# HGRN2 score levels: both token halves of a head packed into one product per level, the second half in reversed token order

A Trainium2 kernel in raw Bass, reviewed for correctness before it was run.

## The reference

~~~python
import jax, jax.numpy as jnp
from jax import lax
import numpy as np
D_MODEL = 1024
BATCH = 1
SEQ = 256
DEPTH = 2
D_A = 512
CONV_WIDTH = 3
H_B = 4
DK_B = 128
DV_B = 128
D_BK = H_B * DK_B
D_BV = H_B * DV_B
HGRN_CHUNK = 16
G_C = 4
GC_CH = 128
D_C = G_C * GC_CH
SGU_CHUNK = 128
D_FF = 2816
N_EXPERTS = 8
TOP_K = 2
D_FF_EXPERT = 2816
N_DENSE = (DEPTH + 1) // 2
N_MOE = DEPTH // 2
N_IN = 3 * D_A + 2 * D_BK + 2 * D_BV + 2 * D_C + 3 * D_MODEL
EPS = 1e-6
LB_FLOOR = 1e-30
kernel_name = "hybrid_conv_hgrn2_gmlp_moe_adaln"
def rmsnorm(x, w):
    xf = x.astype(jnp.float32)
    y = xf * lax.rsqrt(jnp.mean(xf * xf, axis=-1, keepdims=True) + EPS)
    return (y * w.astype(jnp.float32)).astype(x.dtype)
def short_conv_mixer(gate_b, gate_c, h, conv_w):
    z = gate_c * h
    seq = z.shape[1]
    zp = jnp.pad(z, ((0, 0), (CONV_WIDTH - 1, 0), (0, 0)))
    y = conv_w[0] * zp[:, CONV_WIDTH - 1:CONV_WIDTH - 1 + seq]
    for k in range(1, CONV_WIDTH):
        y = y + conv_w[k] * zp[:, CONV_WIDTH - 1 - k:CONV_WIDTH - 1 - k + seq]
    return gate_b * y
def hgrn2_mixer(q, f_raw, i, g, lb, norm_w):
    bsz, seq, _ = q.shape
    nc = seq // HGRN_CHUNK
    f32 = jnp.float32
    fr = f_raw.astype(f32)
    lb = lb.astype(f32)
    log_f = jnp.logaddexp(jnp.log(jnp.maximum(lb, LB_FLOOR)), jnp.log1p(-lb) + jax.nn.log_sigmoid(fr))
    k = (1.0 - lb) * jax.nn.sigmoid(-fr)
    qf = jax.nn.silu(q.astype(f32))
    v = i.astype(f32)
    def to_chunks(t, d):
        return t.reshape(bsz, nc, HGRN_CHUNK, H_B, d).transpose(1, 0, 3, 2, 4)
    xs = (to_chunks(qf, DK_B), to_chunks(k, DK_B), to_chunks(v, DV_B), to_chunks(log_f, DK_B))
    causal = jnp.tril(jnp.ones((HGRN_CHUNK, HGRN_CHUNK), dtype=bool))[:, :, None]
    def chunk_step(state, inp):
        qc, kc, vc, lc = inp
        b = jnp.cumsum(lc, axis=2)
        diff = b[:, :, :, None, :] - b[:, :, None, :, :]
        decay = jnp.where(causal, jnp.exp(jnp.where(causal, diff, 0.0)), 0.0)
        scores = jnp.einsum('bhtd,bhsd,bhtsd->bhts', qc, kc, decay)
        o = (jnp.einsum('bhts,bhsv->bhtv', scores, vc)
             + jnp.einsum('bhtd,bhdv->bhtv', qc * jnp.exp(b), state))
        b_last = b[:, :, -1:, :]
        new_state = (jnp.exp(b_last[:, :, 0, :])[..., None] * state
                     + jnp.einsum('bhsd,bhsv->bhdv', kc * jnp.exp(b_last - b), vc))
        return new_state, o
    state0 = jnp.zeros((bsz, H_B, DK_B, DV_B), f32)
    _, o = lax.scan(chunk_step, state0, xs)
    o = o.transpose(1, 0, 3, 2, 4).reshape(bsz, seq, H_B, DV_B)
    o = o * lax.rsqrt(jnp.mean(o * o, axis=-1, keepdims=True) + EPS) * norm_w.astype(f32).reshape(H_B, DV_B)
    o = o.reshape(bsz, seq, D_BV) * jax.nn.silu(g.astype(f32))
    return o.astype(q.dtype)
def chunked_sgu(u, v, norm_w, w_s, b_s):
    bsz, seq, _ = u.shape
    v = rmsnorm(v, norm_w)
    vg = v.reshape(bsz, seq // SGU_CHUNK, SGU_CHUNK, G_C, GC_CH)
    tril = jnp.tril(jnp.ones((SGU_CHUNK, SGU_CHUNK), dtype=w_s.dtype))
    mixed = jnp.einsum('gts,bnsgc->bntgc', w_s * tril, vg) + b_s.T[None, None, :, :, None]
    return u * mixed.reshape(bsz, seq, D_C)
def hybrid_mixer(h, lb, w_in, conv_w, hgrn_norm_w, sgu_norm_w, sgu_w, sgu_b, w_br_a, w_br_b, w_br_c, w_o):
    sizes = (D_A, D_A, D_A, D_BK, D_BK, D_BV, D_BV, D_C, D_C, D_MODEL, D_MODEL, D_MODEL)
    split_idx = np.cumsum(sizes)[:-1].tolist()
    proj = h @ w_in
    (a_b, a_c, a_h, b_q, b_f, b_i, b_g, c_u, c_v, gate_a, gate_b, gate_c) = jnp.split(proj, split_idx, axis=-1)
    y_a = short_conv_mixer(a_b, a_c, a_h, conv_w) @ w_br_a
    y_b = hgrn2_mixer(b_q, b_f, b_i, b_g, lb, hgrn_norm_w) @ w_br_b
    y_c = chunked_sgu(c_u, c_v, sgu_norm_w, sgu_w, sgu_b) @ w_br_c
    merged = jax.nn.sigmoid(gate_a) * y_a + jax.nn.sigmoid(gate_b) * y_b + jax.nn.sigmoid(gate_c) * y_c
    return merged @ w_o
def swiglu(h, w1, w3, w2):
    return (jax.nn.silu(h @ w1) * (h @ w3)) @ w2
def moe_swiglu(h, router_w, router_b, w1, w3, w2):
    logits = (h @ router_w).astype(jnp.float32) + router_b.astype(jnp.float32)
    top_v, top_i = lax.top_k(logits, TOP_K)
    top_p = jax.nn.softmax(top_v, axis=-1)
    gates = jnp.sum(jax.nn.one_hot(top_i, N_EXPERTS, dtype=jnp.float32) * top_p[..., None], axis=-2)
    gates = gates.astype(h.dtype)
    out = jnp.zeros_like(h)
    for e in range(N_EXPERTS):
        out = out + gates[..., e:e + 1] * swiglu(h, w1[e], w3[e], w2[e])
    return out
def setup_inputs(seed: int = 0) -> dict:
    key = jax.random.key(seed)
    ks = jax.random.split(key, 32)
    f32 = jnp.float32
    def nrm(k, shape, scale):
        return jax.random.normal(k, shape, f32) * scale
    return {
        "x": nrm(ks[0], (BATCH, SEQ, D_MODEL), 1.0),
        "c": nrm(ks[1], (BATCH, D_MODEL), 1.0),
        "ada_w": nrm(ks[2], (DEPTH, D_MODEL, 6 * D_MODEL), D_MODEL ** -0.5),
        "ada_b": nrm(ks[3], (DEPTH, 6 * D_MODEL), 0.02),
        "norm_mix_w": 1.0 + nrm(ks[4], (DEPTH, D_MODEL), 0.02),
        "norm_ffn_w": 1.0 + nrm(ks[5], (DEPTH, D_MODEL), 0.02),
        "w_in": nrm(ks[6], (DEPTH, D_MODEL, N_IN), D_MODEL ** -0.5),
        "conv_w": nrm(ks[7], (DEPTH, CONV_WIDTH, D_A), CONV_WIDTH ** -0.5),
        "hgrn_lb_logits": nrm(ks[8], (DEPTH, D_BK), 0.5),
        "hgrn_norm_w": 1.0 + nrm(ks[9], (DEPTH, D_BV), 0.02),
        "sgu_norm_w": 1.0 + nrm(ks[10], (DEPTH, D_C), 0.02),
        "sgu_w": nrm(ks[11], (DEPTH, G_C, SGU_CHUNK, SGU_CHUNK), SGU_CHUNK ** -0.5),
        "sgu_b": 1.0 + nrm(ks[12], (DEPTH, G_C, SGU_CHUNK), 0.1),
        "w_br_a": nrm(ks[13], (DEPTH, D_A, D_MODEL), D_A ** -0.5),
        "w_br_b": nrm(ks[14], (DEPTH, D_BV, D_MODEL), D_BV ** -0.5),
        "w_br_c": nrm(ks[15], (DEPTH, D_C, D_MODEL), D_C ** -0.5),
        "w_o": nrm(ks[16], (DEPTH, D_MODEL, D_MODEL), D_MODEL ** -0.5),
        "ffn_w1": nrm(ks[17], (N_DENSE, D_MODEL, D_FF), D_MODEL ** -0.5),
        "ffn_w3": nrm(ks[18], (N_DENSE, D_MODEL, D_FF), D_MODEL ** -0.5),
        "ffn_w2": nrm(ks[19], (N_DENSE, D_FF, D_MODEL), D_FF ** -0.5),
        "moe_router_w": nrm(ks[20], (N_MOE, D_MODEL, N_EXPERTS), D_MODEL ** -0.5),
        "moe_router_b": nrm(ks[21], (N_MOE, N_EXPERTS), 0.01),
        "moe_w1": nrm(ks[22], (N_MOE, N_EXPERTS, D_MODEL, D_FF_EXPERT), D_MODEL ** -0.5),
        "moe_w3": nrm(ks[23], (N_MOE, N_EXPERTS, D_MODEL, D_FF_EXPERT), D_MODEL ** -0.5),
        "moe_w2": nrm(ks[24], (N_MOE, N_EXPERTS, D_FF_EXPERT, D_MODEL), D_FF_EXPERT ** -0.5),
        "final_norm_w": 1.0 + nrm(ks[25], (D_MODEL,), 0.02),
    }
def reference(x, c, ada_w, ada_b, norm_mix_w, norm_ffn_w, w_in, conv_w, hgrn_lb_logits, hgrn_norm_w,
              sgu_norm_w, sgu_w, sgu_b, w_br_a, w_br_b, w_br_c, w_o, ffn_w1, ffn_w3, ffn_w2,
              moe_router_w, moe_router_b, moe_w1, moe_w3, moe_w2, final_norm_w):
    p = jax.nn.softmax(hgrn_lb_logits.astype(jnp.float32), axis=0)
    lb_all = jnp.clip(jnp.cumsum(p, axis=0) - p[0:1], 0.0, 1.0)
    c_act = jax.nn.silu(c)
    for l in range(DEPTH):
        mod = (c_act @ ada_w[l] + ada_b[l])[:, None, :]
        sh1, sc1, g1, sh2, sc2, g2 = jnp.split(mod, 6, axis=-1)
        h = rmsnorm(x, norm_mix_w[l]) * (1.0 + sc1) + sh1
        x = x + g1 * hybrid_mixer(h, lb_all[l], w_in[l], conv_w[l], hgrn_norm_w[l], sgu_norm_w[l], sgu_w[l],
                                  sgu_b[l], w_br_a[l], w_br_b[l], w_br_c[l], w_o[l])
        h = rmsnorm(x, norm_ffn_w[l]) * (1.0 + sc2) + sh2
        j = l // 2
        if l % 2 == 0:
            ffn = swiglu(h, ffn_w1[j], ffn_w3[j], ffn_w2[j])
        else:
            ffn = moe_swiglu(h, moe_router_w[j], moe_router_b[j], moe_w1[j], moe_w3[j], moe_w2[j])
        x = x + g2 * ffn
    return rmsnorm(x, final_norm_w)
_drawn_inputs = setup_inputs
def setup_inputs(seed=0):
    import zlib
    import numpy as np
    out = dict(_drawn_inputs(seed))
    spreads = {}
    factors = {'hgrn_lb_logits': 3.821,
     'hgrn_norm_w': 14.009,
     'sgu_norm_w': 17.71,
     'moe_router_b': 33.455,
     'final_norm_w': 7.944,
     'norm_ffn_w': 3.29}
    for name, (base, spread) in spreads.items():
        noise = np.random.default_rng([zlib.crc32(name.encode()), seed]).standard_normal(out[name].shape)
        drawn = base * np.exp(spread * noise) if base else spread * noise
        out[name] = __import__('jax').numpy.asarray(drawn.astype(out[name].dtype))
    for name, factor in factors.items():
        out[name] = (out[name] * factor).astype(out[name].dtype)
    return out
~~~

## The kernel before

This version passed the check below.

Parts that the change does not touch are left out, as marked.

~~~python
from contextlib import ExitStack
import concourse.bass as bass
from concourse import mybir
P = 128
F32 = mybir.dt.float32
F32R = mybir.dt.float32r
I32 = mybir.dt.int32
U32 = mybir.dt.uint32
U8 = mybir.dt.uint8
ALU = mybir.AluOpType
ACT = mybir.ActivationFunctionType
AX_X = mybir.AxisListType.X
T = 256
TT = T // P
D = 1024
KD = D // P
HB = 4
FF = 2816
NF = FF // P
NE = 8
DEPTH = 2
EPS = 1e-6
LB_FLOOR = 1e-30
NLEV = 9
CAP = 128
JEX = -(-T // CAP) - 1
REX = (2 * T) // (CAP + 1)
MAXI = NE + REX
XROWS = CAP + -(-MAXI * CAP // P) * P
YFIRST = (NE - 1) * CAP
YROWS = YFIRST + -(-((MAXI - NE + 1) * CAP + 1) // P) * P
ZERO_BLOCKS = [("y", r) for r in range(YFIRST, YROWS, P)] + [("x", r) for r in range(CAP, XROWS, P)]
COLS = {n: 512 * c for c, n in enumerate(["ab", "ac", "ah", "q", "f", "i", "g", "u", "v"])}
GATE0 = {"a": 4608, "b": 5632, "c": 6656}
NO_LEVEL = [("f", 0), ("f", 1), ("q", 0), ("q", 1), ("i", 1)]
HEAD_GROUPS = ["f", "q", "ab", "ac", "ah", "i", "v", "u", "g"]
BRANCHES = ["a", "c", "b"]
WO_ORDER = [(0, 0), (1, 0), (0, 1), (1, 1), (2, 0), (2, 1), (3, 0), (3, 1)]
ADA_B, LB_ROW, NA_ROWS = 0, 96, 104
NMIX, NFFN, CONV, HNW, SNW, NB_ROWS = 0, 16, 32, 56, 64, 72
PIECE = 1024
GROUPS = [list(range(4 * g, min(4 * g + 4, NF))) for g in range(-(-NF // 4))]
WIDE_ROWS = [0, 1]
TAIL, MIXED = 4, 5
HID = 2 * KD * len(WIDE_ROWS) + KD + KD // 2
NPC = HID + NF
MIXED0 = HID - KD // 2
RAW = 11
SPL = 6
AHEAD = SPL - 1
assert NPC % RAW == 0 and NPC % SPL == 0 and NPC % 3 == 0
NADA = 6 * DEPTH
START = [(s, h, p) for h in range(2) for s in (1, 0) for p in range(4)]
DIRECT = [(1, 0, 2), (0, 0, 2)]
PRODUCTS = [piece for piece in START if piece not in DIRECT]
START_GROUPS = HEAD_GROUPS[:2]
START_UNITS = [(0, g, j) for g in START_GROUPS for j in range(2)]
ADA_ORDER = [0, 1, 2, 3, 4, 5, 6, 7, 11, 8, 9, 10]
FFN_ADA = [5, 6, 7]
DOWN_ADA = [11]
NORM_SUMS = [7, 6, 11]
LAST_ROWS = 3
BANKWISE = NF - LAST_ROWS
DOWN_TAKE = [int(f % 2 == 0 and f < 2 * KD) for f in range(NF)]
assert sum(DOWN_TAKE) == KD * len(DOWN_ADA)
FFN_TAKE = [3, 3, 2] * 3 + [0, 0]
assert sum(FFN_TAKE) == KD * len(FFN_ADA)
FFN_SUM_AT = next(p for p in range(NF // 2) if sum(FFN_TAKE[:p + 1]) >= KD) + 1
G_W1 = [8, 8, 24, 24, 36, 44]
G_END = [16, 16, 32, 32, 40, 44]
TURN_AT = {20: (0, 1), 36: (2, 3), HID: (4,)}
TURNED = [20, 20, 36, 36, HID]
ROUTE_AT = [12, 18, 24, 32]
GATHER_AT = HID + 8
FINAL = [[slice(0, D)], [slice(0, D // 2), slice(D // 2, D)]]
LAST_TURN = 2
FILL_NORM, FILL_LOGITS = 6, 2
FILL_X, FILL_SCALE, FILL_SUM, FILL_SHIFT, FILL_CHUNK = 6, 5, 4, 3, 6
FILL_LOWER = 11
# ... lines 80 to 113 left out
UNITS = unit_plan()
EVENTS = event_plan()
UNIT_AT = {k: n for n, (k, _) in enumerate(UNITS)}
EVENT_AT = {k: n for n, (k, _) in enumerate(EVENTS)}
# ... lines 118 to 136 left out
SIGNAL, NSPLIT = unit_signals()
# ... lines 138 to 189 left out
PIECES = dense_pieces()
RAW0 = len(PIECES)
SPLIT_POS = [pos for pos, p in enumerate(PIECES) if p[0] == "split"]
ADA_POS = [pos for pos, p in enumerate(PIECES) if p[0][0] in ("ada", "start")]
MOD_POS = [pos for pos, p in enumerate(PIECES) if p[0][0] == "mod"]
START_ADA = len(PRODUCTS)
WHOLE_AT = {len(START) // 2 - 1 + (0, 2, 4, 6)[n]: [n] for n in range(4)}
WIDE = 64
MORE_AT = len(START) + 3
ADA_DONE = {s: START_ADA + KD * n for n, s in enumerate(s for s in ADA_ORDER if s != 1)}
FFN_END = SIGNAL["ffn", NF - 1][2]
FILL_FROM = FFN_END - 10
ZERO_AT = {SPLIT_POS[FILL_FROM + 2 * n]: b for n, b in enumerate(ZERO_BLOCKS)}
# ... lines 203 to 205 left out
def program(nc, x, c, ada_w, ada_b, norm_mix_w, norm_ffn_w, w_in, conv_w, lb_logits, hgrn_norm_w,
            sgu_norm_w, sgu_w, sgu_b, w_br_a, w_br_b, w_br_c, w_o, ffn_w1, ffn_w3, ffn_w2,
            router_w, router_b, moe_w1, moe_w3, moe_w2, final_norm_w, out):
    W_BR = {"a": w_br_a, "b": w_br_b, "c": w_br_c}
    with ExitStack() as ctx:
        def sb(name, shape, dt=F32):
            return ctx.enter_context(nc.sbuf_tensor(name, shape, dt))
        def sem(name):
            return ctx.enter_context(nc.semaphore(name))
        psU = [ctx.enter_context(nc.psum_tensor(f"psU{i}", [P, 512], F32)) for i in range(4)]
        psA = [ctx.enter_context(nc.psum_tensor(f"psA{i}", [P, 512], F32)) for i in range(4)]
        T_BANKS = [psA[2 * (EVENT_AT["gather0"] % 2) + j] for j in range(2)]
        Y_BANKS = [psA[2 * ((EVENT_AT["gather0"] + 1) % 2) + j] for j in range(2)]
# ... lines 219 to 221 left out
        with ExitStack() as dense:
            hS = dense.enter_context(nc.sbuf_tensor("hS", [P, 2, KD, T], F32R))
            merged = dense.enter_context(nc.sbuf_tensor("merged", [P, KD, T], F32))
# ... lines 225 to 227 left out
        adacc = sb("adacc", [P, D])
        xT = sb("xT", [P, KD, T])
        sig = sb("sig", [P, 4, 512])
        with ExitStack() as ffn:
            hid_hi = ffn.enter_context(nc.sbuf_tensor("hid_hi", [P, NF + 2, T], F32R))
            hid_16 = ffn.enter_context(nc.sbuf_tensor("hid_16", [P, 16, T], F32R))
        work = sb("work", [P, 10, 1024])
        sc = sb("sc", [P, 3, HB, P])
        masks = sb("masks", [P, NLEV - 1, P], U8)
        wT = sb("wT", [P, DEPTH, HB, P])
        sgub = sb("sgub", [P, DEPTH, HB, P])
        vecs = sb("vecs", [P, NA_ROWS + NB_ROWS])
        mod = sb("mod", [P, DEPTH, 48])
        wm = sb("wm", [P, DEPTH, 2, KD])
        cact = sb("cact", [P, KD])
        lbs = sb("lbs", [P, DEPTH, 3, HB])
        ident = sb("ident", [P, P])
        ones = sb("ones", [P, P])
        tri = sb("tri", [P, P])
# ... lines 247 to 266 left out
        mx8 = sb("mx8", [P, 2, 8])
        ix8 = sb("ix8", [P, 2, 8], U32)
        ov = sb("ov", [P, 8, NE * JEX])
        total = sb("total", [P, 3, 2 * NE * JEX])
        picked = sb("picked", [P, REX, NE * JEX])
        FB, KB, QB, GB, QT, KT, ITOK, AB, AC, AH = (work[:, j, :] for j in range(10))
        VTOK, UB, GS, YB, OSQ, OSD = AB, AC, KB, FB, KT, QT
        hid_lo = [hid_16[:, f, :] for f in range(16)] \
            + [yS[:, f // HB, f % HB, :] for f in range(NF - 16)]
        xrow = sig[:, :, :].rearrange("p a b -> p (a b)").rearrange("p (t d) -> p t d", t=TT)
        stackA = merged[:, 0, 0:P]
        stackB = merged[:, 1, 0:P]
        stackC = merged[:, 2, 0:P]
        wrow = AC.rearrange("p (l g s) -> p l g s", l=DEPTH, g=HB)
        def whole(n):
            return work[:, (0, 1, 2, 6)[n], :]
        htok = work[:, 0:2, :]
        oacc = work[:, 4:6, :]
        ye = work[:, 6, :]
# ... lines 286 to 297 left out
        xrows = nc.dram_tensor("token_rows", (XROWS, D), F32, kind="Internal").ap()
        yrows = nc.dram_tensor("expert_rows", (YROWS, D), F32, kind="Internal").ap()
        s_small = sem("small_loaded")
        s_x = sem("x_loaded")
        s_more = sem("later_small_loaded")
        s_fw = sem("finalw_loaded")
        s_out = sem("out_stored")
        s_fhi = sem("ffn_tile_high")
        s_flo = sem("ffn_tile_low")
        s_sqsum = sem("squares_summed")
        s_cleared = sem("level_operands_cleared")
        s_dn = sem("down_first_bank_of_pair_ready")
        s_dx = sem("down_first_bank_of_pair_added")
        s_afree = sem("ada_products")
        s_mpc = sem("mod_piece_used")
        s_whole = [sem(f"whole_piece_{n}_loaded") for n in range(4)]
        s_rows = sem("rows_free")
        s_half = sem("half_section_summed")
        s_hf = sem("first_chunks_ready")
        s_c = sem("condition_loaded")
# ... lines 318 to 339 left out
        s_vst = sem("v_stat_ready")
        s_osq = sem("o_squares_ready")
        s_y = sem("branch_input_ready")
        s_yh = sem("branch_input_high")
        s_yl = sem("branch_input_low")
        s_mh = sem("merged_high")
        s_ml = sem("merged_low")
        s_mg = sem("merged_ready")
        s_mt = sem("merged_rows_turned")
        s_sel = sem("selection_ready")
        s_gw = sem("g2_columns_ready")
        s_fr = sem("final_reciprocal")
        s_items = sem("items_ready")
        s_prob = sem("top2_prob_ready")
        s_fill = sem("dram_rows_zeroed")
        s_idx = sem("row_indices_ready")
        s_xst = sem("token_rows_scattered")
        s_xld = sem("expert_tokens_loaded")
        s_yst = sem("expert_rows_stored")
# ... lines 359 to 492 left out
        def _(pool):
# ... lines 494 to 501 left out
            pool.affine_select(out=ident[:, :], in_=ident[:, :], compare_op=ALU.not_equal, fill=1.0, base=0,
                               pattern=[[-1, P]], channel_multiplier=1).then_inc(s_const, 1)
            pool.iota(iotas[:, 0, :], pattern=[[0, P]], base=0, channel_multiplier=1).then_inc(s_const, 1)
            pool.iota(iotas[:, 1, :], pattern=[[1, P]], base=0, channel_multiplier=0).then_inc(s_const, 1)
            link(pool.memset(tri[:, :], 1.0))
            pool.affine_select(out=tri[:, :], in_=tri[:, :], compare_op=ALU.is_ge, fill=0.0, base=0,
                               pattern=[[1, P]], channel_multiplier=-1).then_inc(s_const, 1)
            pool.iota(slots[:, :], pattern=[[1, CAP]], base=1, channel_multiplier=0,
                      allow_small_or_imprecise_dtypes=True).then_inc(s_const, 1)
            pool.iota(small[:, 8:16], pattern=[[1, NE]], base=0, channel_multiplier=0,
                      allow_small_or_imprecise_dtypes=True).then_inc(s_const, 1)
            pool.iota(ov[:, 0, :], pattern=[[0, JEX], [1, NE]], base=1, channel_multiplier=0,
                      allow_small_or_imprecise_dtypes=True).then_inc(s_const, 1)
            pool.iota(ov[:, 1, :], pattern=[[CAP, JEX], [0, NE]], base=CAP, channel_multiplier=0,
                      allow_small_or_imprecise_dtypes=True).then_inc(s_const, 1)
            pool.memset(sc[:, :, :, :], 0.0).then_inc(s_sc, 1)
            pool.wait_ge(s_ev, EVENT_AT[(0, "o")] + 1)
            pool.memset(sc[:, :, :, :], 0.0).then_inc(s_sc, 1)
            pool.wait_ge(s_ev, EVENT_AT["down1"] + 1)
            pool.memset(work[:, 4:6, :], 0.0).then_inc(s_cleared, 1)
            pool.wait_ge(s_fill, 16 * len(ZERO_BLOCKS))
            pool.dma_start(yrows[YROWS - 1:YROWS, :], scf[0:1, 0:D]).then_inc(s_yst, 16)
            pool.memset(stored[:, :], 0.0).then_inc(s_ye, 1)
            pool.wait_ge(s_ev, EVENT_AT[("ada", 9)] + 1)
            pool.dma_start(fwbc, final_norm_w.rearrange("(a d) -> a d", a=1).to_broadcast([P, D])).then_inc(s_fw, 16)
            pool.wait_ge(s_idx, 1)
            pool.wait_ge(s_uA, emptied(UNITS, UNIT_AT[("htok", 3)], "A"))
            for k in range(2):
                for tt in range(TT):
# ... lines 531 to 552 left out
        def _(pe):
# ... lines 554 to 562 left out
            def open_event(key):
# ... lines 564 to 569 left out
                return psA[2 * (n % 2)], psA[2 * (n % 2) + 1]
            def mm(o, a, b, start, stop):
                return pe.matmul(o, a, b, start=start, stop=stop, skip_group_check=True)
            def next_split():
# ... lines 574 to 577 left out
            PASSES = ((0, 0), (0, 1), (1, 0))
# ... lines 579 to 589 left out
                        if chunk and j == 0:
                            order = [(m, kk) for kk in range(4) for m in range(2)]
                        for m, kk in order:
                            if chunk and j == 0 and m == 0:
                                chunk(4 * q + kk)
                            last = tile(bank[:, m * T:(m + 1) * T], w, 4 * q + kk, kk * 256 + m * P,
                                        q == 0 and m == 0 and kk == 0, q == 1 and kk == 3)
                        last.then_inc(s_used, 1)
                    yield j
            def project_rows(key):
                banks = [open_unit(key(tt)) for tt in range(TT)]
                for q in range(4):
                    w = next_split()
                    for tt in range(TT):
                        for kk in range(2):
                            for wp, hp in ((0, 0), (1, 0), (0, 1)):
                                last = mm(banks[tt][:, :], hS[:, hp, 2 * q + kk, tt * P:(tt + 1) * P],
                                          w[wp][:, kk * 512:(kk + 1) * 512], (q, kk, wp, hp) == (0, 0, 0, 0),
                                          (q, kk, hp) == (3, 1, 1))
                    last.then_inc(s_used, 1)
                    if q % 2:
                        yield q // 2
            def half_rows(banks, nq, x):
                for q in range(nq):
                    w = next_split()
                    for tt in range(TT):
# ... lines 616 to 631 left out
            def stat_pair(bank, count, j):
# ... lines 633 to 636 left out
                if j == 3:
                    last.then_inc(s_ev, 1)
                return last
            def stat_sum(bank, n):
                pe.wait_ge(s_sqsum, n + 1)
                return mm(bank[:, 0:T], ones[:, :], sig[:, 0, 0:T], True, False)
            def ada_sum(s, bank=None, ks=range(KD)):
                pe.wait_ge(s_afree, ADA_DONE[s])
                if bank is None:
# ... lines 646 to 649 left out
                if ks[-1] == KD - 1:
                    last.then_inc(s_unit if s in NORM_SUMS else s_ev, 1)
            def fill(bank, count):
                for _ in range(count):
# ... lines 654 to 665 left out
            def half_section(s, h):
# ... lines 667 to 670 left out
                for m in range(4):
                    last = mm(bank[:, m * WIDE:(m + 1) * WIDE], acc[:, (4 * h + m) * P:(4 * h + m + 1) * P], ones[:, 0:WIDE],
                              first, m == 3)
                    first = False
                last.then_inc(s_half if s else s_ev, 1)
            def stream(bank, count):
                for _ in range(count):
                    mm(bank[:, 0:T], ones[:, :], sgub[:, 0, 0:2, :].rearrange("p g t -> p (g t)"), True, True)
            def row_factors(bank):
                pe.wait_ge(s_rdiag, 1)
                for tt in range(TT):
                    last = mm(bank[:, tt * P:(tt + 1) * P], factor[:, tt, :], ident[:, :], tt == 0, tt == TT - 1)
                last.then_inc(s_ev, 1)
            def start_units():
                keys = [(0, g, j) for g in START_GROUPS for j in range(2)]
# ... lines 686 to 703 left out
                for n, key in enumerate(keys):
                    w = next_split()
                    for m in range(2):
                        for kk in range(4):
                            if n == 0 and m == 0:
                                pe.wait_ge(s_h, kk + 1)
                            last = tile(banks[n][:, m * T:(m + 1) * T], w, 4 + kk, kk * 256 + m * P, False, kk == 3)
                    last.then_inc(s_used, 1)
            def level(l, j):
                if j == 0:
                    pe.wait_ge(s_uD, emptied(UNITS, UNIT_AT[(l, "q", 1)], "D"))
                else:
                    pe.wait_ge(s_qk, l * (NLEV - 1) + j)
                banks = open_event((l, "lev", j))
                ks, qs = (KB, QB) if j == 0 else (KT, QT)
                for tt in range(TT if j < NLEV - 1 else 1):
                    for h in range(HB):
                        s0 = h * T + tt * P
                        t0 = s0 if j < NLEV - 1 else h * T + P
                        last = mm(banks[tt][:, h * P:(h + 1) * P], ks[:, s0:s0 + P], qs[:, t0:t0 + P], True, True)
                last.then_inc(s_ev, 1)
            def sgu_mix(l):
                pe.wait_ge(s_uD, emptied(UNITS, UNIT_AT[(l, "v", 1)], "D"))
                banks = open_event((l, "sgu"))
                for g in range(HB):
                    for tt in range(TT):
                        col = (g % 2) * T + tt * P
                        last = mm(banks[g // 2][:, col:col + P], VTOK[:, tt * 512 + g * P:tt * 512 + (g + 1) * P],
                                  wT[:, l, g, :], True, True)
                last.then_inc(s_ev, 1)
            def attend(l):
                pe.wait_ge(s_eD, emptied(EVENTS, EVENT_AT[(l, "lev", NLEV - 1)], "D"))
                pe.wait_ge(s_uA, emptied(UNITS, UNIT_AT[(l, "i", 1)], "A"))
                banks = open_event((l, "o"))
                for h in range(HB):
# ... lines 739 to 743 left out
                    last = mm(o[:, col + P:col + T], v1, sc[:, 1, h, :], False, True)
                last.then_inc(s_ev, 1)
            def head_stat(l):
                pe.wait_ge(s_osq, l + 1)
                banks = open_event((l, "ostat"))
                for j in range(2):
                    last = mm(banks[j][:, :], ones[:, :], OSQ[:, j * 512:(j + 1) * 512], True, True)
                last.then_inc(s_ev, 1)
            def mixer(l):
                if l == 0:
# ... lines 754 to 763 left out
                    start_units()
                    pe.wait_ge(s_h, KD)
                def chunk(k):
                    pe.wait_ge(s_h, 2 * KD * l + k + 1)
                lev = 0
                if l == 0:
                    turn_gating()
                for g in HEAD_GROUPS:
                    if l == 0 and g in START_GROUPS:
                        continue
                    rows = g in ("i", "v")
                    run = project_rows(lambda j: (l, g, j)) if rows else \
                        project(lambda j: (l, g, j), chunk if g == "f" else None)
                    for j in run:
                        if lev < NLEV and (g, j) not in NO_LEVEL:
                            level(l, lev)
                            lev += 1
                        if (g, j) == ("u", 0):
                            sgu_mix(l)
                            attend(l)
                        if (g, j) == ("g", 0):
# ... lines 785 to 821 left out
            def dense_ffn():
                for pair in range(NF // 2):
                    banks = [open_unit(("ffn", 2 * pair + m)) for m in range(2)]
                    for which in range(2):
                        for q in range(2):
# ... lines 827 to 832 left out
                            for m, kk in order:
                                k = 4 * q + kk
                                if pair == 0 and which == 0 and m == 0:
                                    pe.wait_ge(s_h, KD + k + 1)
                                last = tile(banks[m][:, which * T:(which + 1) * T], w, k, kk * 256 + m * P,
                                            k == 0, k == KD - 1)
# ... lines 839 to 1038 left out
        def _(act):
# ... lines 1040 to 1076 left out
            for j in range(4):
                copy(xT[:, 2 * j:2 * j + 2, :].rearrange("p a b -> p (a b)"), unit(("x", j))[:, :]).then_inc(s_uA, 1)
            copy(vecs[:, :], unit(("vec", 0))[:, 0:NA_ROWS + NB_ROWS]).then_inc(s_uA, 1)
            act.wait_ge(s_x, 16)
            for tt in range(TT):
# ... lines 1082 to 1086 left out
            def start_norm():
                std(vst[:, 2:4], vst[:, 0:2], D).then_inc(s_rms, 1)
                bank, _ = event((0, "norm1"))
                copy(rstd[:, :], bank[:, 0:T]).then_inc(s_eA, 1)
                for h in range(2):
                    high_parts(h)
# ... lines 1093 to 1131 left out
            def branch_high(l, n):
                act.wait_ge(s_y, 3 * l + n + 1)
                src = {"a": AH, "c": UB, "b": YB}[BRANCHES[n]]
                copy(yS[:, 0, :, :].rearrange("p a b -> p (a b)"), src).then_inc(s_yh, 1)
            def mixer(l):
                if l:
# ... lines 1138 to 1140 left out
                for g in HEAD_GROUPS:
                    for j in range(2):
# ... lines 1143 to 1145 left out
                        if g == "f":
                            act.activation(half(FB, j), bank[:, :], ACT.Sigmoid)
                            act.activation(half(KB, j), bank[:, :], ACT.Sigmoid, scale=-1.0).then_inc(s_uA, 1)
                        elif g in ("q", "g"):
                            act.activation(sig[:, j, :], bank[:, :], ACT.Sigmoid).then_inc(s_sig, 1)
                        elif g == "v":
                            link(act.activation(sig[:, 2 + j, :], bank[:, :], ACT.Square, accum_out=vst[:, j:j + 1]))
                            std(vst[:, 2 + j:3 + j], vst[:, j:j + 1], 512).then_inc(s_vst, 1)
                        else:
                            if g == "u" and j == 0:
                                act.wait_ge(s_y, 3 * l + 1)
                            copy(half({"ab": AB, "ac": AC, "i": ITOK, "u": UB}[g], j), bank[:, :]).then_inc(s_uA, 1)
                        if (g, j) == ("u", 1):
                            branch_high(l, 0)
                        if (g, j) == ("g", 0):
                            banks = event((l, "ostat"))
                            std(half(OSD, 0), banks[0][:, :], P)
                            std(half(OSD, 1), banks[1][:, :], P).then_inc(s_eA, 1)
                        if (g, j) == ("u", 0):
                            banks = event((l, "o"))
                            act.activation(half(OSQ, 0), banks[0][:, :], ACT.Square)
                            act.activation(half(OSQ, 1), banks[1][:, :], ACT.Square).then_inc(s_osq, 1)
                spares = [psA[2 * (EVENT_AT[e] % 2) + 1] for e in (("ada", 6 * l + 4), (l, "norm2"))]
                def merged_high(i):
                    act.wait_ge(s_mt, 4 * l + i + 1)
                    copy(hS[:, 0, 2 * i:2 * i + 2, :].rearrange("p a b -> p (a b)"), spares[i % 2][:, :]).then_inc(s_mh, 1)
                for n, b in enumerate(BRANCHES):
                    if n:
# ... lines 1174 to 1193 left out
            def ffn_high(f):
                act.wait_ge(s_uD, emptied(UNITS, UNIT_AT[("ffn", f)], "D"))
                copy(hid_hi[:, f, :], sig[:, f % 4, T:2 * T]).then_inc(s_fhi, 1)
            for f in range(NF):
                bank = unit(("ffn", f))
# ... lines 1199 to 1204 left out
            def item_high(i, n):
# ... lines 1206 to 1209 left out
                act.wait_ge(s_used, i * NPC + (USED0 + n - SPL + 1))
                copy(split[:, (NSPLIT + n) % SPL, 0, :], raw[:, pos % RAW, :]).then_inc(s_hi, 1)
            def rows_out(key, dst, j):
                copy(dst[:, j // 2, (j % 2) * 512:(j % 2 + 1) * 512], unit((key, j))[:, :]).then_inc(s_uA, 1)
            for j in range(3):
                rows_out("xtok", oacc, j)
# ... lines 1216 to 1219 left out
            for j in range(2):
                copy(g2bc[:, j * 512:(j + 1) * 512], unit(("g2", j))[:, :]).then_inc(s_uA, 1)
            item_high(0, 1)
            def tokens(bank, j):
                copy(xE[:, 0, 4 * j:4 * j + 4, :].rearrange("p a b -> p (a b)"), bank[:, 0:4 * CAP]).then_inc(s_xhi, 1)
            first_rows = psA[2 * (EVENT_AT["gather0"] % 2)], psA[2 * (EVENT_AT["gather0"] % 2) + 1]
            act.wait_ge(s_tok, 1)
# ... lines 1227 to 1265 left out
            act.wait_ge(s_gate, 1)
            copy(gwT[0:CAP, :], psU[0][0:CAP, 0:T]).then_inc(s_gate, 1)
            for tt in range(TT):
                act.wait_ge(s_add, 2 * tt + 2)
                act.activation(work[:, 8 + tt, :], oacc[:, tt, :], ACT.Square, accum_out=vst[:, tt:tt + 1]).then_inc(s_a, 1)
                step[0] += 1
                act.wait_ge(s_a, step[0])
                std(vst[:, 2 + tt:3 + tt], vst[:, tt:tt + 1], D).then_inc(s_vst, 1)
        @block.vector
        def _(dve):
# ... lines 1276 to 1282 left out
            def low_parts(upto):
                for n in range(split_now[0], min(upto, NSPLIT)):
                    dve.wait_ge(s_hi, n + 1)
                    TTN(split[:, n % SPL, 1, :], raw[:, SPLIT_POS[n] % RAW, :],
                        split[:, n % SPL, 0, :].bitcast(F32), ALU.subtract).then_inc(s_lo, 1)
                split_now[0] = max(split_now[0], min(upto, NSPLIT))
            def unit(key):
# ... lines 1290 to 1299 left out
            def unit_done(key):
                dve.wait_ge(s_uD, emptied(UNITS, UNIT_AT[key], "D"))
            def event(key):
                n = EVENT_AT[key]
                dve.wait_ge(s_ev, n + 1)
                return psA[2 * (n % 2)], psA[2 * (n % 2) + 1]
            TTN, TS, STT = dve.tensor_tensor, dve.tensor_scalar, dve.scalar_tensor_tensor
            BV = NA_ROWS
            link(dve.memset(eps[:, :], EPS))
            link(dve.memset(work[:, 4:6, :], 0.0))
            link(dve.memset(items[:, :], 0.0))
            dve.wait_ge(s_const, 9)
            xor = work[:, 0, 0:P].bitcast(I32)
            above = work[:, 1, 0:P]
            link(TTN(xor, iotas[:, 0, :], iotas[:, 1, :], ALU.bitwise_xor))
            link(TTN(above, iotas[:, 1, :], iotas[:, 0, :], ALU.is_gt))
            settle()
            for j in range(8):
                link(STT(work[:, 2, j * P:(j + 1) * P], xor, float(2 ** j), above, ALU.is_ge, ALU.mult))
            link(dve.tensor_copy(masks[:, 0, :], ident[:, :]))
            settle()
            for j in range(1, 8):
                a = work[:, 2, (j - 1) * P:j * P]
                ins = TTN(masks[:, j, :], a, work[:, 2, j * P:(j + 1) * P], ALU.subtract)
                if j < 7:
                    link(ins)
            ins.then_inc(s_rows, 1)
            dve.wait_ge(s_cact, 1)
            TTN(cact[:, :], cact[:, :], unit("c")[:, 0:KD], ALU.mult).then_inc(s_uD, 1)
            link(dve.memset(lbs[:, 0, 1, :], 1.0))
            link(dve.memset(lbs[:, 0, 2, :], LB_FLOOR))
            unit_done("c")
            def lower_bounds():
                dve.wait_ge(s_cact, 2)
# ... lines 1334 to 1339 left out
            def product(s, k):
# ... lines 1341 to 1351 left out
                else:
                    dve.wait_ge(s_afree, n)
                    STT(acc, raw[:, pos % RAW, :], cact[:, k:k + 1], acc, ALU.mult, ALU.add).then_inc(s_afree, 1)
            def modulate(s):
                l, part = s // 6, s % 6
# ... lines 1357 to 1363 left out
                if part in (1, 4):
# ... lines 1365 to 1369 left out
                    w = BV + (NFFN if second else NMIX) + KD * l
                    STT(wm[:, l, second, :], dst, 1.0, vecs[:, w:w + KD], ALU.add, ALU.mult).then_inc(s_mod, 1)
            def sum_squares(n):
                dve.wait_ge(s_sq, 4 * n + 2)
# ... lines 1374 to 1398 left out
            def start_products(ns):
                for n in ns:
# ... lines 1401 to 1404 left out
                    for kk in range(2):
# ... lines 1406 to 1411 left out
                        else:
                            settle()
                            STT(acc, src, by, acc, ALU.mult, ALU.add).then_inc(s_afree, 1)
            def modulate_half(s, h):
                if s:
# ... lines 1417 to 1421 left out
                sums = bank[:, 0:4 * WIDE].rearrange("p (m r) -> p m r", r=WIDE)[:, :, 0]
                TTN(dst, sums, vecs[:, ADA_B + 8 * s + 4 * h:ADA_B + 8 * s + 4 * h + 4], ALU.add).then_inc(s_v if s else s_eD, 1)
                if s:
                    step[0] += 1
                    settle()
                    w = BV + NMIX + 4 * h
                    STT(wm[:, 0, 0, 4 * h:4 * h + 4], dst, 1.0, vecs[:, w:w + 4], ALU.add, ALU.mult).then_inc(s_mod, 1)
            def start_chunks(h, ks):
                dve.wait_ge(s_mod, h + 1)
                for k in ks:
                    STT(merged[:, k, :], xT[:, k, :], wm[:, 0, 0, k:k + 1], rstd[:, :], ALU.mult,
                        ALU.mult).then_inc(s_xr, 1)
            def start_norm():
                start_products(range(2))
                dve.wait_ge(s_uA, 5)
                TTN(lbs[:, 1, 1, :], vecs[:, LB_ROW + HB:LB_ROW + 2 * HB], vecs[:, LB_ROW:LB_ROW + HB],
                    ALU.subtract).then_inc(s_lbsig, 1)
                start_products(range(2, 5))
                dve.wait_ge(s_rms, 1)
# ... lines 1441 to 1460 left out
                for k in (0, 2):
                    dve.wait_ge(s_hh, k + 2)
                    TTN(hS[:, 1, k:k + 2, :].rearrange("p a b -> p (a b)"), merged[:, k:k + 2, :].rearrange("p a b -> p (a b)"),
                        hS[:, 0, k:k + 2, :].rearrange("p a b -> p (a b)").bitcast(F32), ALU.subtract).then_inc(s_h, 2)
            def norm_low(l, second, k):
                dve.wait_ge(s_hh, KD * (2 * l + second) + k + 1)
                dve.wait_ge(s_xr, KD * (2 * l + second) + k + 1)
                sh = 24 * second + k
                STT(hS[:, 1, k, :], merged[:, k, :], mod[:, l, sh:sh + 1], hS[:, 0, k, :].bitcast(F32),
                    ALU.add, ALU.subtract).then_inc(s_h, 1)
            def half(buf, j):
                return buf[:, j * 512:(j + 1) * 512]
            def prepare(l, j):
                h = 2 ** (j - 1)
                F, G, q, k, qt, kt = (b.rearrange("p (n c h) -> p n c h", c=2, h=h) for b in (FB, GB, QB, KB, QT, KT))
                if j > 1:
                    dve.wait_ge(s_ev, EVENT_AT[(l, "lev", j - 1)] + 1)
                settle()
                if l and j == 1:
                    dve.wait_ge(s_cleared, 1)
                if j == 1:
                    link(dve.tensor_copy(kt[:, :, 0, :], k[:, :, 0, :]))
                else:
                    link(TTN(kt[:, :, 0, :], k[:, :, 0, :], G[:, :, 0, :], ALU.mult))
                TTN(qt[:, :, 1, :], q[:, :, 1, :], F[:, :, 1, :], ALU.mult).then_inc(s_qk, 1)
                if j == NLEV - 1:
                    return
                n = 1024 // (2 * h)
                if j == 1:
                    link(dve.tensor_copy(G[:, :, 0, :], F[:, :, 1, :]))
                else:
                    link(TTN(G[:, :, 0, :], G[:, :, 0, :], F[:, :, 1, h - 1:h].to_broadcast([P, n, h]), ALU.mult))
                settle()
                dve.wait_ge(s_qk, l * (NLEV - 1) + j)
                link(TTN(F[:, :, 1, :], F[:, :, 1, :], F[:, :, 0, h - 1:h].to_broadcast([P, n, h]), ALU.mult))
            def keep_scores(l, j):
                banks = event((l, "lev", j))
                if j == 0:
                    dve.wait_ge(s_sc, l + 1)
                    if l:
                        dve.wait_ge(s_fill, 16 * len(ZERO_BLOCKS))
                        dve.wait_ge(s_yst, 16)
                else:
                    dve.wait_ge(s_eD, emptied(EVENTS, EVENT_AT[(l, "lev", j - 1)], "D"))
                if j == NLEV - 1:
                    ins = dve.tensor_copy(sc[:, 2, :, :].rearrange("p h t -> p (h t)"), banks[0][:, :])
                else:
                    m = masks[:, j:j + 1, :].to_broadcast([P, HB, P])
                    for tt in range(TT):
                        ins = dve.copy_predicated(sc[:, tt, :, :], m, banks[tt][:, :].rearrange("p (h t) -> p h t", h=HB))
                ins.then_inc(s_eD, 1)
            def gated(l, g, j, dst):
                bank = unit((l, g, j))
                dve.wait_ge(s_sig, SIG0[l] + {"q": 0, "g": 2}[g] + j + 1)
                TTN(half(dst, j), sig[:, j, :], bank[:, :], ALU.mult).then_inc(s_uD, 1)
            SIG0 = [0, 4 + NF]
            def turn_gating():
                for l in range(DEPTH):
                    bank = unit(("wt", l))
# ... lines 1520 to 1522 left out
            def mixer(l):
# ... lines 1524 to 1533 left out
                settle()
                link(dve.memset(GB, 1.0))
                for h in range(HB):
                    if h % 2 == 0:
                        lows_beside((l, "f", h // 2))
                    dve.wait_ge(s_uA, emptied(UNITS, UNIT_AT[(l, "f", h // 2)], "A"))
                    o = slice(h * T, (h + 1) * T)
                    link(TS(FB[:, o], FB[:, o], lbs[:, l, 1, h:h + 1], lbs[:, l, 2, h:h + 1], ALU.mult, ALU.add))
                    link(TS(KB[:, o], KB[:, o], lbs[:, l, 1, h:h + 1], None, ALU.mult))
                for j in range(2):
                    gated(l, "q", j, QB)
                unit_done((l, "q", 1))
                prepare(l, 1)
                if l == 0:
                    turn_gating()
                    low_parts(8)
                    for k in range(4):
                        product(2, k)
                for j in range(3):
# ... lines 1553 to 1590 left out
                settle()
                dve.wait_ge(s_qk, (l + 1) * (NLEV - 1))
                lows_beside((l, "u", 0))
                banks = event((l, "sgu"))
# ... lines 1595 to 1610 left out
                def branch_low(n):
                    dve.wait_ge(s_yh, 3 * l + n + 1)
                    src = {"a": AH, "c": UB, "b": YB}[BRANCHES[n]]
                    TTN(yS[:, 1, :, :].rearrange("p a b -> p (a b)"), src,
                        yS[:, 0, :, :].rearrange("p a b -> p (a b)").bitcast(F32), ALU.subtract).then_inc(s_yl, 1)
                branch_low(0)
                def ada_part(n, ks):
                    gates = SIGNAL[(l, "gate" + BRANCHES[n], 0)][2] - 4
                    for k in ks:
# ... lines 1620 to 1756 left out
            SEL, LG, ONE, TWO, GATE, POS, IDX, TMP, CNT = 0, 1, 2, 3, 4, 5, 6, 7, 11
# ... lines 1758 to 1789 left out
            NO = NE * JEX
# ... lines 1791 to 1935 left out
_INS = ["x", "c", "ada_w", "ada_b", "norm_mix_w", "norm_ffn_w", "w_in", "conv_w", "hgrn_lb_logits", "hgrn_norm_w",
        "sgu_norm_w", "sgu_w", "sgu_b", "w_br_a", "w_br_b", "w_br_c", "w_o", "ffn_w1", "ffn_w3", "ffn_w2",
        "moe_router_w", "moe_router_b", "moe_w1", "moe_w3", "moe_w2", "final_norm_w"]
def kernel(**inputs):
# ... lines 1940 to 1945 left out
    for name in _INS:
        a = _np.ascontiguousarray(inputs[name])
        arrays[f"in_{name}_dram"] = a
        args.append(nc.dram_tensor(f"in_{name}_dram", a.shape, _mybir.dt.from_np(a.dtype), kind="ExternalInput").ap())
    o = nc.dram_tensor("out_0_dram", (1, T, D), F32, kind="ExternalOutput").ap()
# ... lines 1951 to 1954 left out
~~~

## The change

At each binary level inside a 128-token half, only half of the key columns and the complementary half of the query columns matter. The change puts the second token half in reversed order into the unused positions, so levels 1 to 7 need one matmul per head instead of two and no zeroed operand buffers. Reversed masks and a reversed destination pick out the second half's scores. The value rows of that half are projected from a reversed copy of the normalised tokens, so the contraction order agrees.

~~~diff
--- before.py
+++ after.py
@@ -233,8 +233,9 @@
             hid_16 = ffn.enter_context(nc.sbuf_tensor("hid_16", [P, 16, T], F32R))
         work = sb("work", [P, 10, 1024])
         sc = sb("sc", [P, 3, HB, P])
         masks = sb("masks", [P, NLEV - 1, P], U8)
+        masks_back = sb("masks_back", [P, NLEV - 1, P], U8)
         wT = sb("wT", [P, DEPTH, HB, P])
         sgub = sb("sgub", [P, DEPTH, HB, P])
         vecs = sb("vecs", [P, NA_ROWS + NB_ROWS])
         mod = sb("mod", [P, DEPTH, 48])
@@ -272,8 +273,9 @@
         FB, KB, QB, GB, QT, KT, ITOK, AB, AC, AH = (work[:, j, :] for j in range(10))
         VTOK, UB, GS, YB, OSQ, OSD = AB, AC, KB, FB, KT, QT
         hid_lo = [hid_16[:, f, :] for f in range(16)] \
             + [yS[:, f // HB, f % HB, :] for f in range(NF - 16)]
+        h_back = xE
         xrow = sig[:, :, :].rearrange("p a b -> p (a b)").rearrange("p (t d) -> p t d", t=TT)
         stackA = merged[:, 0, 0:P]
         stackB = merged[:, 1, 0:P]
         stackC = merged[:, 2, 0:P]
@@ -304,9 +306,8 @@
         s_out = sem("out_stored")
         s_fhi = sem("ffn_tile_high")
         s_flo = sem("ffn_tile_low")
         s_sqsum = sem("squares_summed")
-        s_cleared = sem("level_operands_cleared")
         s_dn = sem("down_first_bank_of_pair_ready")
         s_dx = sem("down_first_bank_of_pair_added")
         s_afree = sem("ada_products")
         s_mpc = sem("mod_piece_used")
@@ -345,8 +346,9 @@
         s_mh = sem("merged_high")
         s_ml = sem("merged_low")
         s_mg = sem("merged_ready")
         s_mt = sem("merged_rows_turned")
+        s_back = sem("reversed_tokens_ready")
         s_sel = sem("selection_ready")
         s_gw = sem("g2_columns_ready")
         s_fr = sem("final_reciprocal")
         s_items = sem("items_ready")
@@ -516,10 +518,8 @@
                       allow_small_or_imprecise_dtypes=True).then_inc(s_const, 1)
             pool.memset(sc[:, :, :, :], 0.0).then_inc(s_sc, 1)
             pool.wait_ge(s_ev, EVENT_AT[(0, "o")] + 1)
             pool.memset(sc[:, :, :, :], 0.0).then_inc(s_sc, 1)
-            pool.wait_ge(s_ev, EVENT_AT["down1"] + 1)
-            pool.memset(work[:, 4:6, :], 0.0).then_inc(s_cleared, 1)
             pool.wait_ge(s_fill, 16 * len(ZERO_BLOCKS))
             pool.dma_start(yrows[YROWS - 1:YROWS, :], scf[0:1, 0:D]).then_inc(s_yst, 16)
             pool.memset(stored[:, :], 0.0).then_inc(s_ye, 1)
             pool.wait_ge(s_ev, EVENT_AT[("ada", 9)] + 1)
@@ -595,16 +595,21 @@
                             last = tile(bank[:, m * T:(m + 1) * T], w, 4 * q + kk, kk * 256 + m * P,
                                         q == 0 and m == 0 and kk == 0, q == 1 and kk == 3)
                         last.then_inc(s_used, 1)
                     yield j
-            def project_rows(key):
+            def project_rows(key, back):
                 banks = [open_unit(key(tt)) for tt in range(TT)]
+                if back:
+                    pe.wait_ge(s_back, 2 * key(0)[0] + 2)
                 for q in range(4):
                     w = next_split()
                     for tt in range(TT):
                         for kk in range(2):
                             for wp, hp in ((0, 0), (1, 0), (0, 1)):
-                                last = mm(banks[tt][:, :], hS[:, hp, 2 * q + kk, tt * P:(tt + 1) * P],
+                                tokens = hS[:, hp, 2 * q + kk, tt * P:(tt + 1) * P]
+                                if tt and back:
+                                    tokens = h_back[:, hp, 2 * q + kk, :]
+                                last = mm(banks[tt][:, :], tokens,
                                           w[wp][:, kk * 512:(kk + 1) * 512], (q, kk, wp, hp) == (0, 0, 0, 0),
                                           (q, kk, hp) == (3, 1, 1))
                     last.then_inc(s_used, 1)
                     if q % 2:
@@ -714,14 +719,17 @@
                     pe.wait_ge(s_uD, emptied(UNITS, UNIT_AT[(l, "q", 1)], "D"))
                 else:
                     pe.wait_ge(s_qk, l * (NLEV - 1) + j)
                 banks = open_event((l, "lev", j))
-                ks, qs = (KB, QB) if j == 0 else (KT, QT)
-                for tt in range(TT if j < NLEV - 1 else 1):
-                    for h in range(HB):
-                        s0 = h * T + tt * P
-                        t0 = s0 if j < NLEV - 1 else h * T + P
-                        last = mm(banks[tt][:, h * P:(h + 1) * P], ks[:, s0:s0 + P], qs[:, t0:t0 + P], True, True)
+                for h in range(HB):
+                    o = slice(h * P, (h + 1) * P)
+                    if j == 0:
+                        mm(banks[0][:, o], KB[:, h * T:h * T + P], QB[:, h * T:h * T + P], True, True)
+                        last = mm(banks[1][:, o], KT[:, HB * P + h * P:HB * P + (h + 1) * P], QB[:, h * T + P:(h + 1) * T], True, True)
+                    elif j < NLEV - 1:
+                        last = mm(banks[0][:, o], KT[:, o], QT[:, o], True, True)
+                    else:
+                        last = mm(banks[0][:, o], KT[:, h * T:h * T + P], QT[:, h * T + P:(h + 1) * T], True, True)
                 last.then_inc(s_ev, 1)
             def sgu_mix(l):
                 pe.wait_ge(s_uD, emptied(UNITS, UNIT_AT[(l, "v", 1)], "D"))
                 banks = open_event((l, "sgu"))
@@ -771,9 +779,9 @@
                 for g in HEAD_GROUPS:
                     if l == 0 and g in START_GROUPS:
                         continue
                     rows = g in ("i", "v")
-                    run = project_rows(lambda j: (l, g, j)) if rows else \
+                    run = project_rows(lambda j: (l, g, j), g == "i") if rows else \
                         project(lambda j: (l, g, j), chunk if g == "f" else None)
                     for j in run:
                         if lev < NLEV and (g, j) not in NO_LEVEL:
                             level(l, lev)
@@ -1156,8 +1164,12 @@
                                 act.wait_ge(s_y, 3 * l + 1)
                             copy(half({"ab": AB, "ac": AC, "i": ITOK, "u": UB}[g], j), bank[:, :]).then_inc(s_uA, 1)
                         if (g, j) == ("u", 1):
                             branch_high(l, 0)
+                        if (g, j) == ("ab", 1):
+                            act.wait_ge(s_h, KD * (2 * l + 1))
+                            for part in range(2):
+                                copy(h_back[:, part, :, :], hS[:, part, :, T - 1:P - 1:-1]).then_inc(s_back, 1)
                         if (g, j) == ("g", 0):
                             banks = event((l, "ostat"))
                             std(half(OSD, 0), banks[0][:, :], P)
                             std(half(OSD, 1), banks[1][:, :], P).then_inc(s_eA, 1)
@@ -1305,24 +1317,25 @@
                 return psA[2 * (n % 2)], psA[2 * (n % 2) + 1]
             TTN, TS, STT = dve.tensor_tensor, dve.tensor_scalar, dve.scalar_tensor_tensor
             BV = NA_ROWS
             link(dve.memset(eps[:, :], EPS))
-            link(dve.memset(work[:, 4:6, :], 0.0))
             link(dve.memset(items[:, :], 0.0))
             dve.wait_ge(s_const, 9)
             xor = work[:, 0, 0:P].bitcast(I32)
-            above = work[:, 1, 0:P]
+            above, below = work[:, 1, 0:P], work[:, 1, P:2 * P]
             link(TTN(xor, iotas[:, 0, :], iotas[:, 1, :], ALU.bitwise_xor))
             link(TTN(above, iotas[:, 1, :], iotas[:, 0, :], ALU.is_gt))
+            link(TTN(below, iotas[:, 0, :], iotas[:, 1, :], ALU.is_gt))
             settle()
             for j in range(8):
                 link(STT(work[:, 2, j * P:(j + 1) * P], xor, float(2 ** j), above, ALU.is_ge, ALU.mult))
+                link(STT(work[:, 3, j * P:(j + 1) * P], xor, float(2 ** j), below, ALU.is_ge, ALU.mult))
             link(dve.tensor_copy(masks[:, 0, :], ident[:, :]))
+            link(dve.tensor_copy(masks_back[:, 0, :], ident[:, ::-1]))
             settle()
-            for j in range(1, 8):
-                a = work[:, 2, (j - 1) * P:j * P]
-                ins = TTN(masks[:, j, :], a, work[:, 2, j * P:(j + 1) * P], ALU.subtract)
-                if j < 7:
+            for row, dst in ((2, masks), (3, masks_back)):
+                ins = TTN(dst[:, 1:8, :].rearrange("p j t -> p (j t)"), work[:, row, 0:7 * P], work[:, row, P:8 * P], ALU.subtract)
+                if row == 2:
                     link(ins)
             ins.then_inc(s_rows, 1)
             dve.wait_ge(s_cact, 1)
             TTN(cact[:, :], cact[:, :], unit("c")[:, 0:KD], ALU.mult).then_inc(s_uD, 1)
@@ -1475,17 +1488,27 @@
                 F, G, q, k, qt, kt = (b.rearrange("p (n c h) -> p n c h", c=2, h=h) for b in (FB, GB, QB, KB, QT, KT))
                 if j > 1:
                     dve.wait_ge(s_ev, EVENT_AT[(l, "lev", j - 1)] + 1)
                 settle()
-                if l and j == 1:
-                    dve.wait_ge(s_cleared, 1)
-                if j == 1:
-                    link(dve.tensor_copy(kt[:, :, 0, :], k[:, :, 0, :]))
-                else:
+                if j == NLEV - 1:
                     link(TTN(kt[:, :, 0, :], k[:, :, 0, :], G[:, :, 0, :], ALU.mult))
-                TTN(qt[:, :, 1, :], q[:, :, 1, :], F[:, :, 1, :], ALU.mult).then_inc(s_qk, 1)
-                if j == NLEV - 1:
+                    TTN(qt[:, :, 1, :], q[:, :, 1, :], F[:, :, 1, :], ALU.mult).then_inc(s_qk, 1)
                     return
+                f4, g4, q4, k4 = (b.rearrange("p (a t n c h) -> p a t n c h", a=HB, t=TT, c=2, h=h) for b in (FB, GB, QB, KB))
+                for tt in range(TT):
+                    kp, qp = (b[:, 0:HB * P].rearrange("p (a t) -> p a t", a=HB) for b in (KT, QT))
+                    if tt:
+                        kp, qp = kp[:, :, ::-1], qp[:, :, ::-1]
+                    kp, qp = (b.rearrange("p a (n c h) -> p a n c h", c=2, h=h) for b in (kp, qp))
+                    if j == 1:
+                        link(dve.tensor_copy(kp[:, :, :, 0, :], k4[:, :, tt, :, 0, :]))
+                    else:
+                        link(TTN(kp[:, :, :, 0, :], k4[:, :, tt, :, 0, :], g4[:, :, tt, :, 0, :], ALU.mult))
+                    ins = TTN(qp[:, :, :, 1, :], q4[:, :, tt, :, 1, :], f4[:, :, tt, :, 1, :], ALU.mult)
+                    if tt:
+                        ins.then_inc(s_qk, 1)
+                    else:
+                        link(ins)
                 n = 1024 // (2 * h)
                 if j == 1:
                     link(dve.tensor_copy(G[:, :, 0, :], F[:, :, 1, :]))
                 else:
@@ -1504,11 +1527,12 @@
                     dve.wait_ge(s_eD, emptied(EVENTS, EVENT_AT[(l, "lev", j - 1)], "D"))
                 if j == NLEV - 1:
                     ins = dve.tensor_copy(sc[:, 2, :, :].rearrange("p h t -> p (h t)"), banks[0][:, :])
                 else:
-                    m = masks[:, j:j + 1, :].to_broadcast([P, HB, P])
                     for tt in range(TT):
-                        ins = dve.copy_predicated(sc[:, tt, :, :], m, banks[tt][:, :].rearrange("p (h t) -> p h t", h=HB))
+                        m = (masks_back if tt else masks)[:, j:j + 1, :].to_broadcast([P, HB, P])
+                        ins = dve.copy_predicated(sc[:, 1, :, ::-1] if tt and j else sc[:, tt, :, :], m,
+                                                  banks[tt if j == 0 else 0][:, :].rearrange("p (h t) -> p h t", h=HB))
                 ins.then_inc(s_eD, 1)
             def gated(l, g, j, dst):
                 bank = unit((l, g, j))
                 dve.wait_ge(s_sig, SIG0[l] + {"q": 0, "g": 2}[g] + j + 1)
@@ -1539,8 +1563,11 @@
                     dve.wait_ge(s_uA, emptied(UNITS, UNIT_AT[(l, "f", h // 2)], "A"))
                     o = slice(h * T, (h + 1) * T)
                     link(TS(FB[:, o], FB[:, o], lbs[:, l, 1, h:h + 1], lbs[:, l, 2, h:h + 1], ALU.mult, ALU.add))
                     link(TS(KB[:, o], KB[:, o], lbs[:, l, 1, h:h + 1], None, ALU.mult))
+                settle()
+                link(dve.tensor_copy(KT[:, HB * P:2 * HB * P].rearrange("p (a t) -> p a t", a=HB),
+                                     KB.rearrange("p (a t) -> p a t", a=HB)[:, :, T - 1:P - 1:-1]))
                 for j in range(2):
                     gated(l, "q", j, QB)
                 unit_done((l, "q", 1))
                 prepare(l, 1)
~~~

## The check

The check is the build for the chip, then a run in the instruction-level simulator with its race detector on. The run must end, and the outputs must be finite and agree with the reference within bounds. The ways it can end:

A. it passes
B. a data race: two accesses to the same memory (SBUF, PSUM or DRAM) that nothing orders, a PSUM bank conflict among them
C. a semaphore race: a wait that different increments can meet, or an increment or clear that is not ordered with a wait and can change what the wait sees
D. deadlock or hang: instructions wait on each other for ever, whether the build finds the cycle, the simulator stops, or the run times out
E. NaN or inf turns up in an output or on the way
F. wrong values: finite, but they differ from the reference by more than the check allows
G. a read of memory that was never written or still holds another tile's data, or an access out of bounds
H. the build refuses the kernel: no space, an operand or instruction that the hardware rules do not allow, or a check of the builder such as low-precision accumulation
I. the chip stops the program with an error

## The review, before the run

**Packing.** In the reversed view, token t sits at physical column 127−t. A token with `c=0` in a block of 2h therefore lands in the physical `c=1` half. For j=1..7 the `tt=0` and `tt=1` writes fill KT[:, 0:512] and QT[:, 0:512] completely and without overlap. Dropping the two memsets of `work[:, 4:6]` leaves no unwritten read. Level 8 reads only KT `c=0` and QT `c=1`, both written by `prepare(l, 8)`.

**Masks.** `masks_back[j]` selects s'>t' with xor in [2^(j−1), 2^j). Complementing both indices keeps the xor and turns s'>t' into s<t. The output `sc[:, 1, :, ::-1]` restores column t and leaves rows reversed. At level 0, `ident[:, ::-1]` selects s'=127−t against reversed K and forward Q, and its destination is correctly not reversed. The new `masks` slices 1:8 are differences of adjacent thresholds, as before.

**Values.** sc[:, 1] has reversed rows, so v1 must too. `project_rows(..., g == "i")` takes `h_back` for tt=1. The `v` group stays forward for the SGU. sc[:, 2] pairs with the forward first half.

**KT and QT order.**
- The level-0 copy into KT[:, 512:1024] follows `settle()` and precedes both `gated` q writes. PE's wait on the emptied (l,"q",1) unit covers it by DVE order.
- `prepare(l, 1)` writes only the first half, so it cannot hit level 0.
- For j>1, the wait on event (l,"lev",j−1) protects PE's reads. Level 8 overwrites part of the second half only after level 7.
- In layer 1, QT and KT share bytes with `hid_hi`. The `s_cleared` chain is gone, but DVE has waited for units of (1,"f") and (1,"q"), which PE signals after the down products.

**Counts.** `s_qk` still rises once per level, eight per layer: tt=0 is linked and tt=1 carries the increment. `s_back` rises by 2 per layer against `2 * key(0)[0] + 2`. ACT waits for `s_h` at KD·(2l+1), that is 8 and 24, the values reached when the layer's eight `hS` chunks are complete. ACT makes the copy after (ab,1) and PE needs it at `i`, so there is no cycle.

**PSUM.** For j≥1 nothing writes or reads `banks[1]`. Both predicated copies read `banks[0]`, and the event is released after the second.

**Patterns.** The new operands have three free dimensions (a, n, h). The Trainium skill's DVE scalar-operand page gives tensor-tensor three 3-D patterns, so they fit. Its VectorE page lists step ±1, so a reversed inner step is legal for that engine. PE never receives a reversed operand. The ACT copy reads `hS` as F32R without the bitcast used elsewhere; values already rounded should survive unchanged.

**Startup row.** Row `work[:, 3]` is new scratch for the reversed masks. `whole` uses rows 0, 1, 2 and 6, so it does not clash. `s_rows` fires after the last mask. The visible GB users come later on DVE.

**Least trust: `h_back = xE`.** Visible tensors, plus raw and split sizes inferred from their indexing and about 32 KiB for the dense region, come to roughly 202 KiB. The SBUF page puts usable space near 208 KiB. An 8 KiB `xE` therefore very probably shares bytes with a dense tensor.
- Over `yS` it is safe. `yS` is idle until `branch_high` at (u,1), after PE has finished `i`. In layer 1 the FFN's `hid_lo` reads in `yS` precede unit (1,"ab",1).
- Over `hS`, the copy would overwrite tokens that PE still reads for `ac` and `ah`.

The hidden allocation lines decide this. The choice of a right-shaped F32R buffer and the timing of the copy fit the `yS` placement. The extra 1 KiB for `masks_back` also has to fit in what remains.

Chances: A 63%, B 13%, C 2%, D 3%, E 1%, F 6%, G 3%, H 8%, I 1%.

Forecast: A

## The result

The version failed with a data race.

~~~text
RaceCondition: Single-core race (core 0)
WRITE(work) without proper synchronization with prior op READ(work) which is DVE instruction #126, but this WRITE is only synchronized with DVE instructions through #120.
Prior Instruction I-9907 : DVE TensorTensor wait:S[dve_step]>=62 out=[dt.float32@work_set+5120:[[10240, 128], [4, 128], [1, 2]]] in=[dt.float32@work_set+1024:[[10240, 128], [256, 4], [4, 32], [1, 2]], dt.float32@work_set+3072:[[10240, 128], [256, 4], [4, 32], [1, 2]]] op=AluOpType.mult  update:S[dve_step]++1
Current Instruction I-9911 : DVE TensorTensor out=[dt.float32@work_set+3072:[[10240, 128], [4, 256], [1, 2]]] in=[dt.float32@work_set+3072:[[10240, 128], [4, 256], [1, 2]], dt.float32@work_set+3:[[10240, 128], [4, 256], [0, 2]]] op=AluOpType.mult  update:S[dve_step]++1
~~~

## The repair

A later version passed the same check. Against the failing version:

~~~diff
--- before.py
+++ after.py
@@ -1502,18 +1502,19 @@
                     if j == 1:
                         link(dve.tensor_copy(kp[:, :, :, 0, :], k4[:, :, tt, :, 0, :]))
                     else:
                         link(TTN(kp[:, :, :, 0, :], k4[:, :, tt, :, 0, :], g4[:, :, tt, :, 0, :], ALU.mult))
                     ins = TTN(qp[:, :, :, 1, :], q4[:, :, tt, :, 1, :], f4[:, :, tt, :, 1, :], ALU.mult)
                     if tt:
                         ins.then_inc(s_qk, 1)
                     else:
                         link(ins)
+                settle()
                 n = 1024 // (2 * h)
                 if j == 1:
                     link(dve.tensor_copy(G[:, :, 0, :], F[:, :, 1, :]))
                 else:
                     link(TTN(G[:, :, 0, :], G[:, :, 0, :], F[:, :, 1, h - 1:h].to_broadcast([P, n, h]), ALU.mult))
                 settle()
                 dve.wait_ge(s_qk, l * (NLEV - 1) + j)
                 link(TTN(F[:, :, 1, :], F[:, :, 1, :], F[:, :, 0, h - 1:h].to_broadcast([P, n, h]), ALU.mult))
             def keep_scores(l, j):
~~~

## Why

The fault is on one engine, inside `prepare`. DVE writes the running products `G` without waiting for its own earlier reads of `G`.

The tool's numbers identify the two instructions. `work` rows hold 1024 elements, so `work_set+1024` is KB, `+3072` is GB and `+5120` is KT.

The prior instruction multiplies KB by GB into KT in runs of 2 with step 4. That gives h = 2, so j = 2. Its KB and GB inputs carry no 128-element offset and its output is not reversed, so it is the `tt = 0` trip of `link(TTN(kp[:, :, :, 0, :], k4[:, :, tt, :, 0, :], g4[:, :, tt, :, 0, :], ALU.mult))`.

The current instruction writes GB in place and broadcasts from `work_set+3`. In FB, `F[:, :, 1, h - 1:h]` starts at h + h − 1 = 3 for h = 2. It is therefore `link(TTN(G[:, :, 0, :], G[:, :, 0, :], F[:, :, 1, h - 1:h].to_broadcast([P, n, h]), ALU.mult))` of the same level.

In code order the `tt` loop issues four instructions: kp, qp, kp, qp. The `G` update is the fifth, which matches I-9907 to I-9911. The `settle()` before the loop appears as `wait:S[dve_step]>=62` on I-9907. No wait stands between the loop and the update. DVE thus has proof of completion only through #120, while the reader is #126. The hazard is a write after read.

Level 1 cannot show it. There the kp step copies only K, so nothing in the loop reads `G`. Levels 2 to 7 all contain the pair. By the code the `tt = 1` kp read is exposed in the same way, since it covers the other halves of the columns that the update overwrites. The report names only the first pair.

The version before the change also had no `settle()` between reading `G` and rewriting it, and it passed. Its reader used `G[:, :, 0, :]`, the very access pattern that the update writes. The new reader walks `[[256, 4], [4, 32], [1, 2]]` against the update's `[[4, 256], [1, 2]]`. The old reader stood nearer the write, with one instruction between against three now, so distance does not explain the difference. It fits a checker that accepts a same-queue overwrite when the overwriting instruction works in place, as this `G` update does, and itself reads the same pattern as the earlier reader, but no run isolates that rule.

The repair is one line, `settle()` after the `tt` loop. The modified `prepare` links both kp instructions and the first qp. The wait therefore holds the `G` update until both readers of `G` have finished, which is a real order and not a silencing of the check. The second qp is not linked; it carries the `s_qk` increment. It neither reads nor writes `G`, and the existing `dve.wait_ge(s_qk, l * (NLEV - 1) + j)` still orders its read of `F` before the `F` update.

At j = 1 the new line guards no read of `G`. The repair changes nothing else, so the reversed masks, the `h_back` copy, the packed operands and the removal of `s_cleared` stand as they were in a version that passed.

## On a chip

Harm on a chip looks unlikely, and no run here tests it: the readers and the writer sit on the same queue, with three DVE instructions between the reported pair and one between the `tt = 1` reader and the write. The Trainium skill's "VectorE: DVE Perf Modes" describes a drain after every DVE op before the next starts, which favours the earlier read. It also says that a next op that is not held starts earlier, and the stale results it measures without a semaphore are reads after writes, so it proves neither safety nor harm for this case.

## The review in hindsight

The forecast was A. The only race risk that the review left open concerned the bytes behind `h_back`, which the repair leaves untouched.

The step that stopped short is "`s_qk` still rises once per level, eight per layer: tt=0 is linked and tt=1 carries the increment." The count is right, but the review did not ask which later DVE instruction waits on those increments before it overwrites an operand. Under "KT and QT order" it traced KT and QT between DVE and PE and left out `G` and `F`, which `prepare` both reads and rewrites. Elsewhere "The visible GB users come later on DVE" let program order stand for ordering, though no race was reported between the mask scratch in that row and those users, and the repaired version passed with that scratch unchanged.

The printed code showed the gap. `prepare` calls `settle()` before its reads and again between the `G` and `F` updates, so at those two places the kernel does not rely on DVE order alone. Between the new `tt` loop and the `G` update there is no `settle()`. The diff had replaced one read of `G`, with the same view as the update, by two half reads with another view. The old code had no wait there either and passed, which made the place look settled, but the changed access pattern was reason to check it again.

The findings on packing, masks, patterns and counts are consistent with the repaired version passing.

## What to carry to other kernels

When a change splits one read into several or reshapes its access pattern, list again every later write to those bytes, those on the same engine included, and name the wait that covers each reader. A missing wait that the checker accepted for one access pattern may be refused for another. For a same-engine wait, check that every reader of the overwritten buffer carries the increment that the wait counts or is followed by a compute instruction of that engine that carries it.
